# A change to a kernel

A Trainium2 kernel in Tile. Each change is traced through the code before it is run; then its result is given, and at the end why.

## The inputs

From the reference program:

~~~python
D_MODEL = 1024
BATCH = 1
SEQ = 512
DEPTH = 2
GRID_W = 64
CTX_LEN = 256
N_MIXERS = 3
N_HEADS = 16
N_KV_HEADS = 4
HEAD_DIM = 64
Q_PER_KV = N_HEADS // N_KV_HEADS
WINDOW = 128
ATTN_BLOCK = 128
ATTN_SCALE = HEAD_DIM ** -0.5
ROPE_BASE = 10000.0
ROPE_FREQS = HEAD_DIM // 4
CHUNK = 128
GMLP_WIDTH = D_MODEL
GMLP_GROUPS = 8
GMLP_GROUP_DIM = GMLP_WIDTH // GMLP_GROUPS
CONV_WIDTH = 3
N_EXPERTS = 16
N_EXPERT_GROUPS = 4
EXPERTS_PER_GROUP = N_EXPERTS // N_EXPERT_GROUPS
TOP_K = 2
D_EXPERT = 512
MOE_BLOCK = 128
ALPHA = (2 * DEPTH) ** 0.25
BETA = (8 * DEPTH) ** -0.25
LN_EPS = 1e-5
kernel_name = "hybrid_dit_interleaved_moe"
_drawn_inputs = setup_inputs
def setup_inputs(seed: int = 0) -> dict:
    key = jax.random.key(seed)
    keys = jax.random.split(key, 32)
    kgen = (keys[i] for i in range(32))
    D = D_MODEL
    def nrm(shape, scale):
        return jax.random.normal(next(kgen), shape, jnp.float32) * scale
    n_a = len(range(0, DEPTH, N_MIXERS))
    n_b = len(range(1, DEPTH, N_MIXERS))
    n_c = len(range(2, DEPTH, N_MIXERS))
    qkv_width = (N_HEADS + 2 * N_KV_HEADS) * HEAD_DIM
    return {
        "x": nrm((BATCH, SEQ, D), 1.0),
        "c": nrm((BATCH, D), 1.0),
        "ctx": nrm((BATCH, CTX_LEN, D), 1.0),
        "c_ctx": nrm((D,), 1.0),
        "w_mod": nrm((DEPTH, D, 6 * D), 0.5 * D ** -0.5),
        "b_mod": nrm((DEPTH, 6 * D), 0.02),
        "ln1_g": 1.0 + nrm((DEPTH, D), 0.02),
        "ln1_b": nrm((DEPTH, D), 0.02),
        "ln2_g": 1.0 + nrm((DEPTH, D), 0.02),
        "ln2_b": nrm((DEPTH, D), 0.02),
        "router_w": nrm((D, N_EXPERTS), D ** -0.5),
        "router_bias": nrm((N_EXPERTS,), 0.01),
        "moe_w1": nrm((DEPTH, N_EXPERTS, D, D_EXPERT), D ** -0.5),
        "moe_w3": nrm((DEPTH, N_EXPERTS, D, D_EXPERT), D ** -0.5),
        "moe_w2": nrm((DEPTH, N_EXPERTS, D_EXPERT, D), BETA * D_EXPERT ** -0.5),
        "a_w_qkv": nrm((n_a, D, qkv_width), D ** -0.5),
        "a_w_o": nrm((n_a, N_HEADS * HEAD_DIM, D), BETA * (N_HEADS * HEAD_DIM) ** -0.5),
        "a_sink": nrm((n_a, N_HEADS), 0.5),
        "b_w_in": nrm((n_b, D, 2 * GMLP_WIDTH), D ** -0.5),
        "b_b_in": nrm((n_b, 2 * GMLP_WIDTH), 0.02),
        "b_ln_g": 1.0 + nrm((n_b, GMLP_WIDTH), 0.02),
        "b_ln_b": nrm((n_b, GMLP_WIDTH), 0.02),
        "b_w_s": nrm((n_b, GMLP_GROUPS, CHUNK, CHUNK), 0.5 * CHUNK ** -0.5),
        "b_b_s": 1.0 + nrm((n_b, CHUNK, GMLP_GROUPS), 0.02),
        "b_w_out": nrm((n_b, GMLP_WIDTH, D), BETA * GMLP_WIDTH ** -0.5),
        "c_w_in": nrm((n_c, D, 3 * D), D ** -0.5),
        "c_w_conv": nrm((n_c, CONV_WIDTH, D), CONV_WIDTH ** -0.5),
        "c_w_out": nrm((n_c, D, D), BETA * D ** -0.5),
    }
def setup_inputs(seed=0):
    import zlib
    import numpy as np
    out = dict(_drawn_inputs(seed))
    spreads = {}
    factors = {'ctx': 5.907,
     'b_mod': 3.123,
     'a_sink': 64.0,
     'b_b_in': 8.0,
     'b_ln_g': 64.0,
     'b_ln_b': 64.0,
     'b_b_s': 38.935,
     'router_bias': 2.708}
    for name, (base, spread) in spreads.items():
        noise = np.random.default_rng([zlib.crc32(name.encode()), seed]).standard_normal(out[name].shape)
        drawn = base * np.exp(spread * noise) if base else spread * noise
        out[name] = jnp.asarray(drawn.astype(out[name].dtype))
    for name, factor in factors.items():
        out[name] = (out[name] * factor).astype(out[name].dtype)
    return out
~~~

## The kernel

This version passes the check below. Parts that the changes do not touch are left out, as marked.

~~~python
import math
from contextlib import ExitStack
import concourse.bass as bass
import concourse.tile as tile
from concourse import mybir
from concourse._compat import with_exitstack
F32 = mybir.dt.float32
F32R = mybir.dt.float32r
BF = mybir.dt.bfloat16
I32 = mybir.dt.int32
AF = mybir.ActivationFunctionType
OP = mybir.AluOpType
AX = mybir.AxisListType
ALPHA = 4.0 ** 0.25
EPS = 1e-5
D = 1024
T = 512
NT = 4
E = 16
NEG = -1.0e30
OOB = 16384.0
NS, NP, NU = 28, 12, 8
C_ID, C_COS, C_SIN, C_T16, C_PAIR, C_MISC, C_KEEP = 0, 128, 384, 640, 896, 912, 944
C_MP, C_MN, C_IOTA, C_TRI, C_SEL, C_SELX, C_END = 944, 1072, 1200, 1328, 1456, 1584, 1712
def make_consts():
# ... lines 26 to 37 left out
    sgn = np.tile(np.concatenate([-np.ones(16), np.ones(16)]), 2)[None, :]
# ... lines 39 to 43 left out
    a[:, C_SELX:C_SELX + 128] = (i % 32 == 16)[:, None]
    j = np.arange(16)
    a[:, C_T16:C_T16 + 256] = (j[None, :] <= j[:, None]).astype(np.float32).reshape(1, 256)
    j = np.arange(4)
    a[:, C_PAIR:C_PAIR + 16] = (j[None, :] < j[:, None]).astype(np.float32).reshape(1, 16)
    a[:, C_MISC] = i
    a[:, C_MISC + 1:C_MISC + 5] = j[None, :]
    a[:, C_MISC + 8:C_MISC + 24] = np.arange(16)[None, :]
    return a
@with_exitstack
def hybrid_kernel(ctx: ExitStack, tc: tile.TileContext, A, out, dbg=None, stop=None):
    nc = tc.nc
    dbg = dbg or {}
    V, SC, PE, GP, SP = nc.vector, nc.scalar, nc.tensor, nc.gpsimd, nc.sync
    cst = ctx.enter_context(tc.tile_pool(name="cst", bufs=1))
    S = ctx.enter_context(tc.tile_pool(name="s", bufs=NS))
    XP = ctx.enter_context(tc.tile_pool(name="xp", bufs=6))
    sm = ctx.enter_context(tc.tile_pool(name="sm", bufs=1))
    ps = ctx.enter_context(tc.tile_pool(name="ps", bufs=2, space=bass.MemoryType.PSUM))
    dr = ctx.enter_context(tc.tile_pool(name="dr", bufs=1, space=bass.MemoryType.DRAM))
    pass
    uid = [0]
    def nid():
        uid[0] += 1
        return uid[0]
    def slot(shape, dt=F32, nm="s"):
        return S.tile(shape, dt, name=f"{nm}{nid()}", tag="s")
    def xslot(shape, dt=F32, nm="x"):
        return XP.tile(shape, dt, name=f"{nm}{nid()}", tag="x")
    def pslot():
        return PP[0].tile([128, 640], F32, name=f"P{nid()}", tag="P")
    def hslot(shape, dt=F32, nm="h"):
        return PP[0].tile(shape, dt, name=f"{nm}{nid()}", tag="h")
    def uslot(shape, dt=F32, nm="u"):
        return PP[0].tile(shape, dt, name=f"{nm}{nid()}", tag="u")
    def psA():
        return ps.tile([128, 1024], F32, name=f"pa{nid()}", tag="A", bufs=2)
    def psB():
        return ps.tile([128, 512], F32, name=f"pb{nid()}", tag="B", bufs=2)
    def psT(dt=F32):
        return ps.tile([128, 512], dt, name=f"pt{nid()}", tag="T", bufs=2)
    def small(shape, dt=F32, nm="m", bufs=2):
        return sm.tile(shape, dt, name=f"{nm}_{nid()}", tag=nm, bufs=bufs)
    def tt2(shape, dt=F32, nm="t"):
        return sm.tile(shape, dt, name=f"{nm}_{nid()}", tag="t2", bufs=9)
    dump = lambda name, ap: SP.dma_start(dbg[name], ap) if name in dbg else None
    pieces = [("mod", 0, j) for j in range(16)]
    pieces += [("cT", 0), ("cT", 1)] + [("qkv", j) for j in range(4)]
    pieces += [("xT", j) for j in range(4)]
    pieces += [("qkv", j) for j in range(4, 12)]
    pieces += [("mod", 0, j) for j in range(16, 48)]
    pieces += [("mod", 1, j) for j in range(48)]
    pieces += [("wo", j) for j in range(8)]
    def moe_pieces(l):
        r = []
        for e in range(E):
            r += [("moe", l, e, j) for j in range(8)]
            if e:
                r += [("moe", l, e - 1, j) for j in range(8, 12)]
        return r + [("moe", l, E - 1, j) for j in range(8, 12)]
    pieces += moe_pieces(0)
    pieces += [("winv", j) for j in range(8)] + [("winu", j) for j in range(8)]
    pieces += [("ws",)] + [("wout", j) for j in range(8)]
    pieces += moe_pieces(1)
    pos = {p: i for i, p in enumerate(pieces)}
    KSPLIT = ("qkv", "wo", "moe", "winv", "winu", "wout")
    raws, pairs = {}, {}
    issued, nsplit = [0], [0]
    LS, LR = [4], [8]
    limit = [pos["moe", 0, E - 1, 11] + 1]
    def issue(n):
        while issued[0] < min(n, limit[0]):
            p = pieces[issued[0]]
            src = A[p[0]]
            for q in p[1:]:
                src = src[q]
            t = slot([128, 1024], F32, "raw")
            SP.dma_start(t, src)
            raws[p] = t
            issued[0] += 1
    def split(src):
        hi = slot([128, 1024], F32R, "wh")
        lo = slot([128, 1024], F32R, "wl")
        SC.copy(hi, src)
        V.tensor_sub(lo, src, hi.bitcast(F32))
        return hi, lo
    def ensure_split(n):
        while nsplit[0] < min(n, limit[0]):
            p = pieces[nsplit[0]]
            if p[0] not in KSPLIT:
                if nsplit[0] not in used:
                    return
            else:
                issue(nsplit[0] + 1)
                pairs[p] = split(raws[p])
            nsplit[0] += 1
    used = set()
    def raw(*p):
        i = pos[p]
        used.add(i)
        issue(i + 1)
        return raws[p]
    def hl(*p):
        ensure_split(pos[p] + 1)
        return pairs[p]
    def adv(*p):
        i = pos[p]
        issue(i + 1 + LR[0])
        ensure_split(i + 1 + LS[0])
        issue(i + 1 + LS[0] + LR[0])
    cc = cst.tile([128, C_KEEP], F32, name="cc")
    SC.dma_start(cc, A["consts"][:, :C_KEEP])
    ct = xslot([128, 1024], F32, "ct")
    SC.dma_start(ct[:, :C_END - C_KEEP], A["consts"][:, C_KEEP:])
    cvec = cst.tile([128, 16], F32, name="cvec")
    SC.dma_start(cvec, A["cvec"])
    bcol = cst.tile([128, 2, 32], F32, name="bcol")
    SC.dma_start(bcol, A["bcol"])
    sinkv = cst.tile([128, 16], F32, name="sinkv")
    SC.dma_start(sinkv, A["sink"].to_broadcast([128, 16]))
    rb = cst.tile([128, 16], F32, name="rb")
    SC.dma_start(rb, A["rbias"].to_broadcast([128, 16]))
    rw = cst.tile([128, 8, 16], F32, name="rw")
    SC.dma_start(rw, A["rw"])
    binu = cst.tile([128, 8], F32, name="binu")
    SC.dma_start(binu, A["binu"])
    lncol = cst.tile([128, 2, 4, 8], F32, name="lncol")
    SC.dma_start(lncol, A["lncol"])
    onesf = cst.tile([128, 128], F32, name="onesf")
    GP.memset(onesf, 1.0)
    idf = cc[:, C_ID:C_ID + 128]
    cs = cst.tile([128, 8, 32], F32, name="cs")
    SC.activation(cs[:, :, 0:16], cvec[:, 0:8, None].to_broadcast([128, 8, 16]), AF.Silu)
    SC.activation(cs[:, :, 16:32], cvec[:, 8:16, None].to_broadcast([128, 8, 16]), AF.Silu)
    sel2 = cst.tile([128, 2], F32R, name="sel2")
    V.tensor_copy(sel2[:, 0:1], ct[:, C_SEL - C_KEEP:C_SEL - C_KEEP + 1])
    V.tensor_copy(sel2[:, 1:2], ct[:, C_SELX - C_KEEP:C_SELX - C_KEEP + 1])
    idr = cst.tile([128, 128], F32R, name="idr")
    V.tensor_copy(idr, idf)
    idb = cst.tile([128, 128], BF, name="idb")
    V.tensor_copy(idb, idf)
    mk = cst.tile([128, 2, 128], BF, name="mk")
    V.tensor_copy(mk.rearrange("p a b -> p (a b)"), ct[:, C_MP - C_KEEP:C_MP - C_KEEP + 256])
    iotab = cst.tile([128, 128], BF, name="iotab")
    V.tensor_copy(iotab, ct[:, C_IOTA - C_KEEP:C_IOTA - C_KEEP + 128])
    trib = cst.tile([128, 128], BF, name="trib")
    V.tensor_copy(trib, ct[:, C_TRI - C_KEEP:C_TRI - C_KEEP + 128])
    onesb = cst.tile([128, 128], BF, name="onesb")
    V.memset(onesb, 1.0)
    selr = cst.tile([128, 128], F32R, name="selr")
    V.tensor_copy(selr, ct[:, C_SEL - C_KEEP:C_SEL - C_KEEP + 128])
    nsink = cst.tile([128, 16], F32, name="nsink")
    V.tensor_scalar(nsink, sinkv, -1.0, None, op0=OP.mult)
    mdr = dr.tile([8, D], F32, name="mdr")
    hdr = dr.tile([T, D], F32, name="hdr")
    zdr = [dr.tile([T, D], F32, name=f"zdr{l}") for l in range(2)]
    mcol = [cst.tile([128, 32, 2], F32, name=f"mcol{l}") for l in range(2)]
    gacc = {}
    def gemv(l, j):
# ... lines 203 to 207 left out
        for k in range(4):
            PE.matmul(p[32 * k:32 * k + 32, c0:c0 + 256], cs[:, (j % 2) * 4 + k, :], w[:, k * 256:(k + 1) * 256],
                      start=(j % 2 == 0), stop=(j % 2 == 1), skip_group_check=True)
        adv("mod", l, j)
        if j % 4 < 3:
# ... lines 213 to 218 left out
        if n in (0, 1, 2, 3, 6, 7, 8, 9):
            q = psT()
            for c in range(4):
                PE.matmul(q[:, 2 * c:2 * c + 2], ph[:, c * 128:(c + 1) * 128], sel2, start=(c == 0), stop=False,
                          skip_group_check=True)
                PE.matmul(q[:, 2 * c:2 * c + 2], pl[:, c * 128:(c + 1) * 128], sel2, start=False, stop=True,
                          skip_group_check=True)
            c0 = (n if n < 4 else n - 2) * 4
            m = mcol[l][:, c0:c0 + 4, :]
            V.tensor_tensor(m, q[:, 0:8].rearrange("p (c t) -> p c t", t=2),
                            bcol[:, l, c0:c0 + 4, None].to_broadcast([128, 4, 2]), op=OP.add)
            if n in (2, 3, 8, 9):
                V.tensor_scalar(m, m, 1.0, None, op0=OP.add)
        if n >= 4:
            q = psT()
            PE.matmul(q, selr, ph, start=True, stop=False)
            PE.matmul(q, selr, pl, start=False, stop=True)
            bm = tt2([1, 512], F32, "gb")
            SC.dma_start(bm, A["bmod"][l:l + 1, n * 512:(n + 1) * 512])
# ... lines 238 to 240 left out
            SC.dma_start(mdr[row:row + 1, (n % 2) * 512:(n % 2) * 512 + 512], r)
    def load_row(ap, nm="row", alloc=slot):
        t = alloc([128, D], F32, nm)
        SC.dma_start(t, ap.to_broadcast([128, D]))
        return t
    LS[0], LR[0] = 4, 14
    for j in range(16):
        gemv(0, j)
    dump("mcol", mcol[0][:, 0:16].rearrange("p a b -> p (a b)"))
    def hsplit(src, hi, lo, k, col, n):
        g, b = mcol[0][:, 8 + k, col:col + 1], mcol[0][:, k, col:col + 1]
        tmp = tt2([128, 512], F32, "ht")[:, :n]
        V.tensor_scalar(tmp, src, g, b, op0=OP.mult, op1=OP.add)
        SC.activation(hi, src, AF.Identity, bias=b, scale=g)
        V.tensor_sub(lo, tmp, hi.bitcast(F32))
    cT, hT = {}, {}
    att = ExitStack()
    PP = [att.enter_context(tc.tile_pool(name="ph", bufs=8))]
# ... lines 259 to 265 left out
    for j in range(4):
        hl("qkv", j)
    for a in range(4):
        xr = raw("xT", a)
        hi, lo = hslot([128, 2, 512], F32R, "hTh"), hslot([128, 2, 512], F32R, "hTl")
        for k in range(2):
            hsplit(xr[:, k * 512:(k + 1) * 512], hi[:, k, :], lo[:, k, :], a * 2 + k, 0, 512)
            hT[a * 2 + k] = (hi[:, k, :], lo[:, k, :])
        issue(pos["xT", a] + 1 + LR[0])
    def proj(p, h, i, w, c):
        r = slice(i * 128, (i + 1) * 128)
        for j in range(4):
            wh, wl = hl(w, 4 * c + j)
            for kk in range(2):
                k = 2 * j + kk
                hh, hlo = h[k]
                o = slice(kk * 512, kk * 512 + 512)
                PE.matmul(p, hh[:, r], wh[:, o], start=(k == 0), stop=False)
                PE.matmul(p, hh[:, r], wl[:, o], start=False, stop=False)
                PE.matmul(p, hlo[:, r], wh[:, o], start=False, stop=(k == 7))
    def rope(p, t, nh):
# ... lines 287 to 291 left out
        V.tensor_tensor(t1.rearrange("p (h d) -> p h d", d=64), p.rearrange("p (h d) -> p h d", d=64),
                        cosb[:, None, :].to_broadcast([128, nh, 64]), op=OP.mult)
        pv = p.rearrange("p (h a b i) -> p h a b i", a=2, b=2, i=16)
        tv = t2.rearrange("p (h a b i) -> p h a b i", a=2, b=2, i=16)
        sv = sinb.rearrange("p (a b i) -> p a b i", a=2, b=2)
        for b in range(2):
            V.tensor_tensor(tv[:, :, :, b, :], pv[:, :, :, 1 - b, :],
                            sv[:, None, :, b, :].to_broadcast([128, nh, 2, 16]), op=OP.mult)
        V.tensor_add(t1, t1, t2)
        return t1
# ... lines 302 to 306 left out
    def flush():
        while todo:
            todo.pop(0)()
# ... lines 310 to 323 left out
        V.tensor_tensor(kl, kv_, kh.bitcast(F32), op=OP.subtract)
        def tail():
            for s, src in ((0, kh), (1, kl)):
                pt = psT(F32R)
                for g in range(4):
                    PE.transpose(pt[:, g * 128:(g + 1) * 128], src[:, g].rearrange("p a d -> p (a d)"), idr)
                pv = pt.bitcast(F32).rearrange("p (g n) -> p g n", g=4)
                cp = SC.copy if s == 0 else V.tensor_copy
                if i < 4:
                    for b in range(2):
                        cp(kT[s][b][:, :, i * 128:(i + 1) * 128], pv[:, 2 * b:2 * b + 2])
                else:
                    cp(kTc[s][:, :, (i - 4) * 128:(i - 3) * 128], pv)
        todo.append(tail)
    LS[0], LR[0] = 4, 5
# ... lines 339 to 341 left out
    def gem(n):
        for _ in range(n):
            if nmod[0] < 96:
                gemv(nmod[0] // 48, nmod[0] % 48)
                nmod[0] += 1
# ... lines 347 to 358 left out
        def tail():
            for s in range(2):
                pt = psT(F32R)
                for h in range(4):
                    PE.transpose(pt[:, h * 128:(h + 1) * 128], qbs[s][:, h].rearrange("p a d -> p (a d)"), idr)
                (SC.copy if s == 0 else V.tensor_copy)(qT[c, t][:, s * 4:s * 4 + 4, :],
                                                       pt.bitcast(F32).rearrange("p (g n) -> p g n", g=4))
# ... lines 366 to 374 left out
    OT = {}
    LR[0] = 6
    def att_unit(t, p, prev):
# ... lines 378 to 381 left out
        P = {}
# ... lines 383 to 414 left out
        for _ in pv:
# ... lines 416 to 430 left out
            def mm(i=i, kb=kb, tl=tl):
                for a in range(2):
                    g = 2 * p + a
                    PE.matmul(po[a * 64:(a + 1) * 64, :], Vt[kb // 3][:, kb % 3, g * 64:(g + 1) * 64], tl[:, a, :],
                              start=(i == 0), stop=(i == nb - 1), skip_group_check=True)
# ... lines 436 to 444 left out
    PP[0] = att.enter_context(tc.tile_pool(name="pp", bufs=NP))
# ... lines 446 to 451 left out
    for _ in att_pv(*prev):
# ... lines 453 to 457 left out
    PP[0] = ctx.enter_context(tc.tile_pool(name="pu", bufs=NU))
    def ln_stats(z, w):
        st = small([128, 2, 6], F32, w + "st")
        for i in range(2):
            V.bn_stats(st[:, i, :], z[:, i * 512:(i + 1) * 512])
        return ln_rstd(st, w)
# ... lines 464 to 482 left out
    RT = {}
    def ln1_rows(l):
        ga = load_row(mdr[l * 4:l * 4 + 1, :], alloc=uslot)
        G = load_row(mdr[l * 4 + 2:l * 4 + 3, :], alloc=uslot)
        B = load_row(mdr[l * 4 + 1:l * 4 + 2, :], alloc=uslot)
        g1 = load_row(A["ln1_g"][l:l + 1, :], alloc=uslot)
        b1 = load_row(A["ln1_b"][l:l + 1, :], alloc=uslot)
        t = uslot([128, D], F32, "row")
        GP.tensor_mul(t, G, b1)
        GP.tensor_add(B, B, t)
        GP.tensor_add(B, B, b1)
        V.scalar_tensor_tensor(G, G, 1.0, g1, op0=OP.add, op1=OP.mult)
        SC.mul(g1, g1, ALPHA)
        SC.mul(b1, b1, ALPHA)
        gc = small([128, 8], F32, "gc", 1)
        bc = small([128, 8], F32, "bc", 1)
        V.tensor_mul(gc, mcol[l][:, 24:32, 0], lncol[:, l, 0, :])
        V.tensor_mul(bc, mcol[l][:, 24:32, 0], lncol[:, l, 1, :])
        V.tensor_add(bc, bc, mcol[l][:, 16:24, 0])
        rwg = small([128, 8, 16], F32, "rwg", 1)
        V.tensor_tensor(rwg, rw, gc[:, :, None].to_broadcast([128, 8, 16]), op=OP.mult)
        p = psT()
        for k in range(8):
            PE.matmul(p[:, 0:16], onesf, rwg[:, k, :], start=(k == 0), stop=(k == 7))
        q = psT()
        for k in range(8):
            PE.matmul(q[:, 0:16], bc[:, k:k + 1].to_broadcast([128, 128]), rw[:, k, :], start=(k == 0), stop=(k == 7))
        R = {}
        R["rwg"] = rwg
        R["se"] = small([128, 16], F32, "Rse", 1)
        R["be"] = small([128, 16], F32, "Rbe", 1)
        V.tensor_copy(R["se"], p[:, 0:16])
        V.tensor_copy(R["be"], q[:, 0:16])
        R["sel"] = small([128, 4, 16], BF, "Rsel", 1)
        R["aux"] = small([128, 4, 16, 8], BF, "Raux", 1)
        R["key"] = small([128, 4, 16], F32, "Rkey", 1)
        R["gw"] = small([128, 4, 16], F32, "Rgw", 1)
        R["gi"] = small([128, 16], I32, "Rgi", 1)
        R["g"] = small([128, 16], F32, "Rg", 1)
        GP.tensor_copy(R["aux"][:, :, :, 0], cc[:, C_MISC:C_MISC + 1, None].to_broadcast([128, 4, 16]))
        GP.tensor_copy(R["aux"][:, :, :, 1], cc[:, C_MISC + 1:C_MISC + 5, None].to_broadcast([128, 4, 16]))
        GP.memset(R["aux"][:, :, :, 2], 1.0)
        GP.memset(R["aux"][:, :, :, 6:8], 0.0)
        RT[l] = R
        return ga, g1, b1, G, B
# ... lines 528 to 537 left out
        ns = slice(n * 512, n * 512 + 512)
# ... lines 539 to 541 left out
        def logits():
            pt = psT()
            for k in range(4):
                PE.transpose(pt[:, k * 128:(k + 1) * 128], x[:, n * 512 + k * 128:n * 512 + (k + 1) * 128], idf)
            zt = tt2([128, 512], F32, "zt")
            SC.copy(zt, pt)
            for k in range(4):
                PE.matmul(lg[:, t * 16:(t + 1) * 16], zt[:, k * 128:(k + 1) * 128], RT[l]["rwg"][:, n * 4 + k, :],
                          start=(t + n + k == 0), stop=(n + k == 4), skip_group_check=True)
        return logits
    def route(l, s):
        R = RT[l]
# ... lines 554 to 557 left out
        def order(v, n, r, a, b):
            vj = v[:, :, None, :].to_broadcast([128, n, 4, 4])
            vi = v[:, :, :, None].to_broadcast([128, n, 4, 4])
            V.tensor_tensor(a, vj, vi, op=OP.is_equal)
            V.tensor_tensor(a, a, pair[:, None, :, :].to_broadcast([128, n, 4, 4]), op=OP.mult)
            V.tensor_tensor(b, vj, vi, op=OP.is_gt)
            V.tensor_add(a, a, b)
            V.tensor_reduce(r, a, axis=AX.X, op=OP.add)
        rank = small([128, 16, 4], F32, "rrk", 1)
        order(ss, 16, rank, tt2([128, 16, 4, 4], F32, "ra"), tt2([128, 16, 4, 4], F32, "rb"))
        w2 = small([128, 16, 4], F32, "rw2", 1)
        V.scalar_tensor_tensor(w2, rank, 1.5, ss, op0=OP.is_lt, op1=OP.mult)
        gs = small([128, 4, 4], F32, "rgs", 1)
        V.tensor_reduce(gs.rearrange("p t g -> p (t g)"), w2, axis=AX.X, op=OP.add)
        rg = small([128, 4, 4], F32, "rrg", 1)
        order(gs, 4, rg, tt2([128, 4, 4, 4], F32, "ra"), tt2([128, 4, 4, 4], F32, "rb"))
        win = small([128, 16], F32, "rwn", 1)
        V.tensor_scalar(win, rg.rearrange("p t g -> p (t g)"), 0.5, None, op0=OP.is_lt)
        sel = R["sel"].rearrange("p t (g e) -> p (t g) e", g=4)
        V.scalar_tensor_tensor(sel, rank, 1.5, win[:, :, None].to_broadcast([128, 16, 4]), op0=OP.is_lt, op1=OP.mult)
        pp = psB()[:, 0:64]
        for t in range(4):
            o = pp[:, t * 16:(t + 1) * 16]
            PE.matmul(o, trib, R["sel"][:, t, :], start=(t == 0), stop=(t == 0), skip_group_check=True)
            for a in range(t):
                PE.matmul(o, onesb, R["sel"][:, a, :], start=False, stop=(a == t - 1), skip_group_check=True)
        g = R["gw"]
        den = small([128, 4], F32, "rdn", 1)
        V.tensor_mul(g, s, R["sel"])
        V.tensor_reduce(den, g, axis=AX.X, op=OP.add)
        V.reciprocal(den, den)
        V.tensor_tensor(g, g, den[:, :, None].to_broadcast([128, 4, 16]), op=OP.mult)
        rest = small([128, 4, 16], F32, "rre", 1)
        V.tensor_copy(R["aux"][:, :, :, 3], g)
# ... lines 592 to 595 left out
        key = R["key"].rearrange("p t e -> p (t e)")
        V.scalar_tensor_tensor(key, pp, 1.0, R["sel"].rearrange("p t e -> p (t e)"), op0=OP.add, op1=OP.mult)
        V.tensor_scalar(key, key, -1.0, None, op0=OP.add)
    def slot_index(r, n, gi, g):
        ix = small([128, 8], F32, "six")[:, :n]
        iv = small([128, 8], F32, "siv")[:, :n]
        V.scalar_tensor_tensor(ix, r[:, :, 1], 128.0, r[:, :, 0], op0=OP.mult, op1=OP.add)
        V.tensor_scalar(iv, r[:, :, 2], -OOB, OOB, op0=OP.mult, op1=OP.add)
        V.tensor_add(gi, ix, iv)
        V.tensor_add(g, r[:, :, 3], r[:, :, 4])
        V.tensor_add(g, g, r[:, :, 5])
    def slots(l, e0, e1, eng=V):
        R = RT[l]
        n = e1 - e0
        p = psB()
        for i in range(n):
            for t in range(4):
                oh = small([128, 128], BF, "oh", 6)
                eng.tensor_scalar(oh, iotab, R["key"][:, t, e0 + i:e0 + i + 1], None, op0=OP.is_equal)
                PE.matmul(p[:, i * 8:i * 8 + 8], oh, R["aux"][:, t, e0 + i, :], start=(i == 0 and t == 0),
                          stop=(t == 3), skip_group_check=True)
        r = small([128, 6, 8], F32, "sr")[:, :n]
        V.tensor_copy(r.rearrange("p a b -> p (a b)"), p[:, :n * 8])
        slot_index(r, n, R["gi"][:, e0:e1], R["g"][:, e0:e1])
    last = [None]
    def gather(gi, xg=None):
        if xg is None:
            xg = uslot([128, D], F32, "xg")
        GP.memset(xg, 0.0)
        last[0] = GP.indirect_dma_start(out=xg, out_offset=None, in_=hdr,
                                        in_offset=bass.IndirectOffsetOnAxis(ap=gi, axis=0),
                                        bounds_check=T - 1, oob_is_err=False)
        return xg
    def to_xT(xg):
        xt = [uslot([128, 8, 128], F32R, "xt") for _ in range(2)]
        for a in range(2):
            pt = psT()
            for k in range(4):
                c = (a * 4 + k) * 128
                PE.transpose(pt[:, k * 128:(k + 1) * 128], xg[:, c:c + 128], idf)
            d = slice(a * 4, a * 4 + 4)
            pv = pt.rearrange("p (k n) -> p k n", k=4)
            SC.copy(xt[0][:, d, :], pv)
            V.tensor_sub(xt[1][:, d, :], pv, xt[0][:, d, :].bitcast(F32))
        return xt
    def gemm1(xt, get, adv):
        p = psA()
        for k in range(8):
            w = get(k)
            for a, b in ((0, 0), (0, 1), (1, 0)):
                for n in range(2):
                    ns = slice(n * 512, n * 512 + 512)
                    PE.matmul(p[:, ns], xt[a][:, k, :], w[b][:, ns], start=(k == 0 and a + b == 0),
                              stop=(k == 7 and a == 1))
            adv(k)
        return p
    def glu(p):
        s = tt2([128, 512], F32, "si")
        SC.activation(s, p[:, :512], AF.Silu)
        V.tensor_mul(s, s, p[:, 512:])
        return s
    def to_hT(s):
        pt = psT()
        for k in range(4):
            PE.transpose(pt[:, k * 128:(k + 1) * 128], s[:, k * 128:(k + 1) * 128], idf)
        hh = tt2([128, 512], F32R, "hh")
        hlo = tt2([128, 512], F32R, "hl")
        SC.copy(hh, pt)
        V.tensor_sub(hlo, pt, hh.bitcast(F32))
        return hh, hlo
    def scatter(l, py, g, gi, gf):
        ys = uslot([128, D], F32, "ys")
        for n in range(2):
            SC.mul(ys[:, n * 512:n * 512 + 512], py[n], g)
        GP.tensor_mul(ys, ys, gf)
        GP.indirect_dma_start(out=zdr[l], out_offset=bass.IndirectOffsetOnAxis(ap=gi, axis=0), in_=ys,
                              in_offset=None, bounds_check=T - 1, oob_is_err=False, compute_op=OP.add)
    def gemm2(ht, get, adv):
        py = [psB(), psB()]
        for k in range(4):
            w = get(8 + k)
            for a, b in ((0, 0), (0, 1), (1, 0)):
                for n in range(2):
                    PE.matmul(py[n], ht[a][:, k * 128:(k + 1) * 128], w[b][:, n * 512:n * 512 + 512],
                              start=(k == 0 and a + b == 0), stop=(k == 3 and a == 1))
            adv(8 + k)
        return py
    def moe(l, rest):
        R = RT[l]
        gf = load_row(mdr[l * 4 + 3:l * 4 + 4, :], alloc=xslot)
        slots(l, 0, 1)
        xg = gather(R["gi"][:, 0:1])
        slots(l, 1, 4)
        xt = to_xT(xg)
        pend = None
        LS[0], LR[0] = 6, 8
        def fin():
            e, ht = pend
            py = gemm2(ht, lambda j: hl("moe", l, e, j), lambda j: adv("moe", l, e, j))
            scatter(l, py, R["g"][:, e:e + 1], R["gi"][:, e:e + 1], gf)
        for e in range(E):
            if e + 1 < E:
                xg = gather(R["gi"][:, e + 1:e + 2])
                if e < 2:
                    with tc.issue_after(last[0].ins):
                        rest(2 * e, 2 * e + 2)
            p = gemm1(xt, lambda j: hl("moe", l, e, j), lambda j: adv("moe", l, e, j))
            s = glu(p)
            if e + 1 < E:
                xt = to_xT(xg)
            if e in (1, 5, 9):
                slots(l, e + 3, e + 7, GP)
            if e == 6:
                overflow_plan(l)
            if pend:
                fin()
            pend = (e, to_hT(s))
        fin()
        overflow(l, gf)
        limit[0] = len(pieces)
    def overflow_plan(l):
        R = RT[l]
        pp = psB()[:, :16]
        for t in range(4):
            PE.matmul(pp, onesb, R["sel"][:, t, :], start=(t == 0), stop=(t == 3))
        ov = small([128, 16], F32, "oov", 1)
        t1 = small([128, 16], F32, "ot1", 1)
        V.tensor_scalar(ov, pp, 128.5, None, op0=OP.is_gt)
        for lim in (256.5, 384.5):
            V.tensor_scalar(t1, pp, lim, None, op0=OP.is_gt)
            V.tensor_add(ov, ov, t1)
        cum = small([128, 16], F32, "ocum", 1)
        q = tt2([128, 16, 16], F32, "oq")
        V.tensor_tensor(q, cc[:, C_T16:C_T16 + 256].rearrange("p (a b) -> p a b", a=16),
                        ov[:, None, :].to_broadcast([128, 16, 16]), op=OP.mult)
        V.tensor_reduce(cum, q, axis=AX.X, op=OP.add)
        iota7 = cc[:, C_MISC + 8:C_MISC + 15]
        L = tt2([128, 7, 16], F32, "oL")
        V.tensor_tensor(L, cum[:, None, :].to_broadcast([128, 7, 16]), iota7[:, :, None].to_broadcast([128, 7, 16]),
                        op=OP.is_le)
        eb = small([128, 8], F32, "oeb", 1)
        jb = small([128, 8], F32, "ojb", 1)
        V.tensor_reduce(eb[:, 0:7], L, axis=AX.X, op=OP.add)
        V.tensor_scalar(eb[:, 0:7], eb[:, 0:7], 15.0, None, op0=OP.min)
        V.tensor_tensor(L, L, ov[:, None, :].to_broadcast([128, 7, 16]), op=OP.mult)
        V.tensor_reduce(jb[:, 0:7], L, axis=AX.X, op=OP.add)
        V.tensor_sub(jb[:, 0:7], iota7, jb[:, 0:7])
        V.tensor_scalar(jb[:, 0:7], jb[:, 0:7], 1.0, -128.0, op0=OP.add, op1=OP.mult)
        R["int"] = small([128, 8], I32, "oint", 1)
        V.tensor_copy(R["int"][:, 0:7], eb[:, 0:7])
        V.tensor_copy(R["int"][:, 7:8], cum[:, 15:16])
        V.tensor_tensor(L, cc[:, None, C_MISC + 8:C_MISC + 24].to_broadcast([128, 7, 16]),
                        eb[:, 0:7, None].to_broadcast([128, 7, 16]), op=OP.is_equal)
        Lb = L[:, None, :, :].to_broadcast([128, 4, 7, 16])
        kb = small([128, 4, 7], F32, "okb", 1)
        gb = small([128, 4, 7], F32, "ogb", 1)
        for dst, src in ((kb, R["key"]), (gb, R["gw"])):
            q = tt2([128, 4, 7, 16], F32, "obq")
            V.tensor_tensor(q, src[:, :, None, :].to_broadcast([128, 4, 7, 16]), Lb, op=OP.mult)
            V.tensor_reduce(dst, q, axis=AX.X, op=OP.add)
        V.tensor_tensor(kb, kb, jb[:, None, 0:7].to_broadcast([128, 4, 7]), op=OP.add)
        ab = small([128, 4, 7, 8], BF, "oab", 1)
        V.tensor_copy(ab[:, :, :, 0:3], R["aux"][:, :, 0:7, 0:3])
        V.memset(ab[:, :, :, 6:8], 0.0)
        for i in range(3):
            V.tensor_copy(ab[:, :, :, 3 + i], gb)
            if i < 2:
                V.tensor_sub(gb, gb, ab[:, :, :, 3 + i])
        p = psT()
        for b in range(7):
            for t in range(4):
                oh = small([128, 128], BF, "oh", 6)
                GP.tensor_scalar(oh, iotab, kb[:, t, b:b + 1], None, op0=OP.is_equal)
                PE.matmul(p[:, b * 8:b * 8 + 8], oh, ab[:, t, b, :], start=(b == 0 and t == 0), stop=(t == 3),
                          skip_group_check=True)
        r = small([128, 7, 8], F32, "osr", 1)
        V.tensor_copy(r.rearrange("p a b -> p (a b)"), p[:, :56])
        R["ogi"] = small([128, 7], I32, "ogi", 1)
        R["og"] = small([128, 7], F32, "og", 1)
        slot_index(r, 7, R["ogi"], R["og"])
    def overflow(l, gf):
        R = RT[l]
        why = "blocks past the first of an expert: their count and experts are bounded by the number of tokens"
        n = nc.values_load(R["int"][0:1, 7:8], min_val=0, max_val=7, skip_runtime_bounds_check_because=why)
        wr = {}
        xgs = [uslot([128, D], F32, "xo") for _ in range(2)]
        def fetch(b):
            ew = nc.values_load(R["int"][0:1, b:b + 1], engines=[mybir.EngineType.SP], min_val=0, max_val=E - 1,
                                skip_runtime_bounds_check_because=why)
            for j in range(12):
                wr[b, j] = slot([128, 1024], F32, "raw")
                SP.dma_start(wr[b, j], A["moe"][l, bass.ds(ew, 1), j].rearrange("a p n -> (a p) n"), cond=n > b)
        def block(b):
            xg = xgs[b % 2]
            xt = uslot([128, 8, 128], F32, "xt")
            for a in range(2):
                pt = psT()
                for k in range(4):
                    c = (a * 4 + k) * 128
                    PE.transpose(pt[:, k * 128:(k + 1) * 128], xg[:, c:c + 128], idf)
                (SC.copy if a else V.tensor_copy)(xt[:, a * 4:a * 4 + 4, :], pt.rearrange("p (k n) -> p k n", k=4))
            if b < 6:
                gather(R["ogi"][:, b + 1:b + 2], xgs[1 - b % 2])
            p = psA()
            for k in range(8):
                for i in range(2):
                    ns = slice(i * 512, i * 512 + 512)
                    PE.matmul(p[:, ns], xt[:, k, :], wr[b, k][:, ns], start=(k == 0), stop=(k == 7))
            s = glu(p)
            pt = psT()
            for k in range(4):
                PE.transpose(pt[:, k * 128:(k + 1) * 128], s[:, k * 128:(k + 1) * 128], idf)
            ht = tt2([128, 512], F32, "hh")
            SC.copy(ht, pt)
            py = [psB(), psB()]
            for k in range(4):
                for i in range(2):
                    PE.matmul(py[i], ht[:, k * 128:(k + 1) * 128], wr[b, 8 + k][:, i * 512:i * 512 + 512],
                              start=(k == 0), stop=(k == 3))
            scatter(l, py, R["og"][:, b:b + 1], R["ogi"][:, b:b + 1], gf)
        gather(R["ogi"][:, 0:1], xgs[0])
        fetch(0)
        for b in range(7):
            if b < 6:
                fetch(b + 1)
            with tc.If(n > b):
                block(b)
    def mix_out(l, name, X, lh):
        ga, g1, b1, G, B = ln1_rows(l)
        for j in range(8):
            hl(name, j)
        LS[0], LR[0] = 0, 8
        s = small([128, 4, 16], F32, "rs", 1)
        lg = psB()[:, 0:64]
        st = small([128, 4, 2, 6], F32, "ast", 1)
        for n in range(2):
            for t in range(4):
                f = out_half(l, name, n, lh, X[t], ga, t, lg)
                V.bn_stats(st[:, t, n, :], X[t][:, n * 512:(n + 1) * 512])
                f()
                if n:
                    x = X[t]
                    rstd, nmr = ln_rstd(st[:, t], "a")
                    SC.activation(x, x, AF.Identity, bias=nmr, scale=rstd)
                    h = uslot([128, D], F32, "h")
                    V.tensor_mul(h, x, G)
                    (V if t == 3 else GP).tensor_add(h, h, B)
                    SC.dma_start(hdr[t * 128:(t + 1) * 128, :], h)
                    def sig(t=t, rstd=rstd, nmr=nmr):
                        R = RT[l]
                        u = small([128, 16], F32, "ru")
                        V.scalar_tensor_tensor(u, R["se"], nmr, R["be"], op0=OP.mult, op1=OP.add)
                        V.scalar_tensor_tensor(u, lg[:, t * 16:(t + 1) * 16], rstd, u, op0=OP.mult, op1=OP.add)
                        SC.activation(s[:, t, :], u, AF.Sigmoid)
                    sig()
            adv(name, 4 * n + 3)
        route(l, s)
        def rest(t0, t1):
            for t in range(t0, t1):
                GP.tensor_mul(X[t], X[t], g1)
                GP.tensor_add(X[t], X[t], b1)
                GP.dma_start(zdr[l][t * 128:(t + 1) * 128, :], X[t])
                dump(f"x{2 * l + 1}_{t}", X[t])
        return rest
    X = [xslot([128, D], F32, "x") for _ in range(4)]
    for t in range(4):
        SC.dma_start(X[t], A["x"][t])
    rest = mix_out(0, "wo", X, lambda t, c, s: OT[t, c // 4][:, s, (c % 4) * 128:(c % 4 + 1) * 128])
    if stop == "mix0": return
    moe(0, rest)
    g2 = load_row(A["ln2_g"][0:1, :], alloc=uslot)
    b2 = load_row(A["ln2_b"][0:1, :], alloc=uslot)
    binv = load_row(A["binv"], alloc=uslot)
    lng = load_row(A["blng"], alloc=uslot)
    lnb = load_row(A["blnb"], alloc=uslot)
    gc = small([128, 8], F32, "gc2", 1)
    bc = small([128, 8], F32, "bc2", 1)
    V.tensor_mul(gc, mcol[1][:, 8:16, 0], lncol[:, 0, 2, :])
    V.tensor_mul(bc, mcol[1][:, 8:16, 0], lncol[:, 0, 3, :])
    V.tensor_add(bc, bc, mcol[1][:, 0:8, 0])
    gT = [(slot([128, 2, 512], F32R, "gh"), slot([128, 2, 512], F32R, "gl")) for _ in range(4)]
    X = []
    gk = {k: (gT[k // 2][0][:, k % 2, :], gT[k // 2][1][:, k % 2, :]) for k in range(8)}
    vv = [slot([128, D], F32, "v") for t in range(4)]
    def pre(t):
        x = xslot([128, D], F32, "x")
        SP.dma_start(x, zdr[0][t * 128:(t + 1) * 128, :])
        rstd, nmr = ln_stats(x, "b")
        SC.activation(x, x, AF.Identity, bias=nmr, scale=rstd)
        ts = slice(t * 128, (t + 1) * 128)
        for a in range(2):
            pt = psT()
            for k in range(4):
                c = (a * 4 + k) * 128
                PE.transpose(pt[:, k * 128:(k + 1) * 128], x[:, c:c + 128], idf)
            tmp = tt2([128, 512], F32, "ht")
            for k in range(4):
                kk = a * 4 + k
                V.tensor_scalar(tmp[:, k * 128:(k + 1) * 128], pt[:, k * 128:(k + 1) * 128], gc[:, kk:kk + 1],
                                bc[:, kk:kk + 1], op0=OP.mult, op1=OP.add)
            for b in range(2):
                hi, lo = gT[a * 2 + b]
                tv = tmp[:, b * 256:(b + 1) * 256].rearrange("p (k n) -> p k n", k=2)
                SC.copy(hi[:, :, ts], tv)
                V.tensor_sub(lo[:, :, ts], tv, hi[:, :, ts].bitcast(F32))
        GP.tensor_mul(x, x, g2)
        GP.tensor_add(x, x, b2)
        dump(f"x2_{t}", x)
        X.append(x)
    def vhalf(t, n):
        ns = slice(n * 512, n * 512 + 512)
        p = psB()
        proj(p, gk, t, "winv", n)
        v = vv[t][:, ns]
        V.tensor_add(v, p, binv[:, ns])
        SC.activation(v, v, AF.Gelu_apprx_tanh)
    def vnorm(t):
        v = vv[t]
        rstd, nmr = ln_stats(v, "c")
        SC.activation(v, v, AF.Identity, bias=nmr, scale=rstd)
        V.tensor_mul(v, v, lng)
        V.tensor_add(v, v, lnb)
    issue(pos["winv", 7] + 1)
    for t in range(4):
        pre(t)
    for j in range(8):
        hl("winv", j)
    for t in range(4):
        vhalf(t, 0)
    LS[0], LR[0] = 0, 4
    adv("winv", 7)
    for t in range(4):
        vhalf(t, 1)
        vnorm(t)
    if stop == "layer0": return
    bsr = load_row(A["bs"], alloc=uslot)
    wsr = raw("ws")
    LS[0], LR[0] = 2, 4
    gated = []
    for f in range(8):
        wh, wl = hl("winu", f)
        p = psB()
        for k in range(8):
            ws = slice(k * 128, k * 128 + 128)
            PE.matmul(p, wh[:, ws], gk[k][0], start=(k == 0), stop=False)
            PE.matmul(p, wh[:, ws], gk[k][1], start=False, stop=False)
            PE.matmul(p, wl[:, ws], gk[k][0], start=False, stop=(k == 7))
        adv("winu", f)
        uT = tt2([128, 512], F32, "uT")
        SC.activation(uT, p, AF.Gelu_apprx_tanh, bias=binu[:, f:f + 1])
        p = psT()
        for t in range(4):
            PE.matmul(p[:, t * 128:(t + 1) * 128], vv[t][:, f * 128:(f + 1) * 128],
                      wsr[:, f * 128:(f + 1) * 128], start=(t == 0), stop=(t == 3), skip_group_check=True)
        tm = tt2([128, 512], F32, "sg")
        V.tensor_tensor(tm.rearrange("p (t n) -> p t n", t=4), p.rearrange("p (t n) -> p t n", t=4),
                        bsr[:, None, f * 128:(f + 1) * 128].to_broadcast([128, 4, 128]), op=OP.add)
        V.tensor_mul(tm, tm, uT)
        gp = slot([128, 2, 512], F32R, "gp")
        SC.copy(gp[:, 0, :], tm)
        V.tensor_sub(gp[:, 1, :], tm, gp[:, 0, :].bitcast(F32))
        gated.append(gp)
    rest = mix_out(1, "wout", X, lambda t, c, s: gated[c][:, s, t * 128:(t + 1) * 128])
    if stop == "mix1": return
    moe(1, rest)
    g2 = load_row(A["ln2_g"][1:2, :], alloc=uslot)
    b2 = load_row(A["ln2_b"][1:2, :], alloc=uslot)
    for t in range(4):
        x = slot([128, D], F32, "o")
        SP.dma_start(x, zdr[1][t * 128:(t + 1) * 128, :])
        rstd, nmr = ln_stats(x, "b")
        SC.activation(x, x, AF.Identity, bias=nmr, scale=rstd)
        eng = GP if t < 2 else V
        eng.tensor_mul(x, x, g2)
        eng.tensor_add(x, x, b2)
        SP.dma_start(out[0, t * 128:(t + 1) * 128, :], x)
def host_arrays(inputs):
    import numpy as np
    g = {k: np.asarray(v) for k, v in inputs.items() if not k.startswith("c_w_")}
    r = {}
    c = np.ascontiguousarray
    r["x"] = c(g["x"][0].reshape(4, 128, D))
    r["xT"] = c(g["x"][0].T.reshape(4, 2, 128, T).transpose(0, 2, 1, 3).reshape(4, 128, 1024))
    r["cT"] = c(g["ctx"][0].T.reshape(2, 4, 128, 256).transpose(0, 2, 1, 3).reshape(2, 128, 1024))
    r["cvec"] = c(np.concatenate([g["c"][0].reshape(8, 128).T, g["c_ctx"].reshape(8, 128).T], 1))
    w = g["w_mod"].reshape(2, 2, 4, 128, 24, 256).transpose(0, 4, 1, 3, 2, 5)
    r["mod"] = c(w.reshape(2, 48, 128, 1024))
    r["bmod"] = c(g["b_mod"])
    r["bcol"] = c(g["b_mod"].reshape(2, 6, 8, 128)[:, [0, 1, 3, 4]].reshape(2, 32, 128).transpose(2, 0, 1))
    ln = np.stack([g["ln1_g"], g["ln1_b"], g["ln2_g"], g["ln2_b"]], 1)
    r["lncol"] = c(ln.reshape(2, 4, 8, 128).transpose(3, 0, 1, 2))
    for n in ("ln1_g", "ln1_b", "ln2_g", "ln2_b"):
        r[n] = c(g[n])
    r["rw"] = c(g["router_w"].reshape(8, 128, 16).transpose(1, 0, 2))
    r["rbias"] = c(g["router_bias"].reshape(1, 16))
    r["sink"] = c(g["a_sink"].reshape(1, 16))
    w = g["a_w_qkv"][0].reshape(4, 2, 128, 3, 512)[:, :, :, [2, 0, 1]]
    r["qkv"] = c(w.transpose(3, 0, 2, 1, 4).reshape(12, 128, 1024))
    w = g["a_w_o"][0].reshape(2, 2, 4, 64, 1024).transpose(0, 2, 1, 3, 4).reshape(4, 2, 128, 2, 512)
    r["wo"] = c(w.transpose(3, 0, 2, 1, 4).reshape(8, 128, 1024))
    moe = np.empty((2, E, 12, 128, 1024), np.float32)
    moe[:, :, :8, :, :512] = g["moe_w1"].reshape(2, E, 8, 128, 512)
    moe[:, :, :8, :, 512:] = g["moe_w3"].reshape(2, E, 8, 128, 512)
    moe[:, :, 8:] = g["moe_w2"].reshape(2, E, 4, 128, 1024)
    r["moe"] = moe
    w = g["b_w_in"][0].reshape(8, 128, 2048)
    r["winu"] = c(w[:, :, :1024].reshape(8, 128, 8, 128).transpose(2, 1, 0, 3).reshape(8, 128, 1024))
    r["winv"] = c(w[:, :, 1024:].reshape(4, 2, 128, 2, 512).transpose(3, 0, 2, 1, 4).reshape(8, 128, 1024))
    r["binu"] = c(g["b_b_in"][0, :1024].reshape(8, 128).T)
    r["binv"] = c(g["b_b_in"][:, 1024:])
    r["blng"] = c(g["b_ln_g"])
    r["blnb"] = c(g["b_ln_b"])
    r["ws"] = c(g["b_w_s"][0].transpose(2, 0, 1).reshape(128, 1024))
    r["bs"] = c(g["b_b_s"][0].T.reshape(1, 1024))
    r["wout"] = c(g["b_w_out"][0].reshape(4, 2, 128, 2, 512).transpose(3, 0, 2, 1, 4).reshape(8, 128, 1024))
    r["consts"] = make_consts()
    return r
def kernel(**inputs):
    import concourse.bacc as _bacc
    from concourse.bass_utils import run_bass_kernel_spmd as _run
    nc = _bacc.Bacc("TRN2", target_bir_lowering=False, num_devices=1)
    arrays = host_arrays(inputs)
    A = {k: nc.dram_tensor("in_" + k, a.shape, mybir.dt.from_np(a.dtype), kind="ExternalInput").ap()
         for k, a in arrays.items()}
    out = nc.dram_tensor("out_x", (1, T, D), F32, kind="ExternalOutput").ap()
    with tile.TileContext(nc, schedule_with_timeline_sim=True) as tc:
        hybrid_kernel(tc, A, out)
    r = _run(nc, [{"in_" + k: a for k, a in arrays.items()}], core_ids=[0])
    return r.results[0]["out_x"]
~~~

## The check

Each version is built for the chip and then run in the instruction-level simulator with its race detector on. The run must end, and the outputs must be finite and agree with the reference within bounds. A version can fail by a data race, a semaphore race, a deadlock, NaN or inf, wrong values, a read of memory that it has not written, or a refusal by the build. The simulator fills memory that was never written with NaN and refuses most reads of bytes that still belong to an earlier tile. Tile gives a tile its slot at its first write; tiles of one tag take their slots in the order in which the code first writes them, while other ready work may be reordered; a deadlock over slots is found when the kernel is built.

## Change 1, to the kernel above

~~~diff
--- before.py
+++ after.py
@@ -167,6 +167,9 @@
     SC.dma_start(rw, A["rw"])
     binu = cst.tile([128, 8], F32, name="binu")
     SC.dma_start(binu, A["binu"])
+    binv = []
+    gcol = cst.tile([128, 16], F32, name="gcol")
+    SC.dma_start(gcol, A["gcol"])
     lncol = cst.tile([128, 2, 4, 8], F32, name="lncol")
     SC.dma_start(lncol, A["lncol"])
     onesf = cst.tile([128, 128], F32, name="onesf")
@@ -688,7 +691,7 @@
         slots(l, 1, 4)
         xt = to_xT(xg)
         pend = None
-        LS[0], LR[0] = 6, 8
+        LS[0], LR[0] = 2, 20
         def fin():
             e, ht = pend
             py = gemm2(ht, lambda j: hl("moe", l, e, j), lambda j: adv("moe", l, e, j))
@@ -704,15 +707,18 @@
             if e + 1 < E:
                 xt = to_xT(xg)
             if e in (1, 5, 9):
-                slots(l, e + 3, e + 7, GP)
-            if e == 6:
+                slots(l, e + 3, e + 7)
+            if e == 10:
                 overflow_plan(l)
             if pend:
                 fin()
             pend = (e, to_hT(s))
         fin()
+        limit[0] = len(pieces)
+        if l == 0:
+            issue(pos["winv", 7] + 1)
+            binv.append(load_row(A["binv"], alloc=uslot))
         overflow(l, gf)
-        limit[0] = len(pieces)
     def overflow_plan(l):
         R = RT[l]
         pp = psB()[:, :16]
@@ -815,11 +821,14 @@
             scatter(l, py, R["og"][:, b:b + 1], R["ogi"][:, b:b + 1], gf)
         gather(R["ogi"][:, 0:1], xgs[0])
         fetch(0)
-        for b in range(7):
-            if b < 6:
-                fetch(b + 1)
-            with tc.If(n > b):
-                block(b)
+        fetch(1)
+        with tc.If(n > 0):
+            block(0)
+            for b in range(1, 7):
+                if b < 6:
+                    fetch(b + 1)
+                with tc.If(n > b):
+                    block(b)
     def mix_out(l, name, X, lh):
         ga, g1, b1, G, B = ln1_rows(l)
         for j in range(8):
@@ -863,23 +872,23 @@
     rest = mix_out(0, "wo", X, lambda t, c, s: OT[t, c // 4][:, s, (c % 4) * 128:(c % 4 + 1) * 128])
     if stop == "mix0": return
     moe(0, rest)
+    X = [xslot([128, D], F32, "x") for _ in range(4)]
+    for t in range(4):
+        SP.dma_start(X[t], zdr[0][t * 128:(t + 1) * 128, :])
     g2 = load_row(A["ln2_g"][0:1, :], alloc=uslot)
     b2 = load_row(A["ln2_b"][0:1, :], alloc=uslot)
-    binv = load_row(A["binv"], alloc=uslot)
-    lng = load_row(A["blng"], alloc=uslot)
-    lnb = load_row(A["blnb"], alloc=uslot)
+    for j in range(4):
+        hl("winv", j)
     gc = small([128, 8], F32, "gc2", 1)
     bc = small([128, 8], F32, "bc2", 1)
     V.tensor_mul(gc, mcol[1][:, 8:16, 0], lncol[:, 0, 2, :])
     V.tensor_mul(bc, mcol[1][:, 8:16, 0], lncol[:, 0, 3, :])
     V.tensor_add(bc, bc, mcol[1][:, 0:8, 0])
     gT = [(slot([128, 2, 512], F32R, "gh"), slot([128, 2, 512], F32R, "gl")) for _ in range(4)]
-    X = []
     gk = {k: (gT[k // 2][0][:, k % 2, :], gT[k // 2][1][:, k % 2, :]) for k in range(8)}
     vv = [slot([128, D], F32, "v") for t in range(4)]
     def pre(t):
-        x = xslot([128, D], F32, "x")
-        SP.dma_start(x, zdr[0][t * 128:(t + 1) * 128, :])
+        x = X[t]
         rstd, nmr = ln_stats(x, "b")
         SC.activation(x, x, AF.Identity, bias=nmr, scale=rstd)
         ts = slice(t * 128, (t + 1) * 128)
@@ -901,24 +910,20 @@
         GP.tensor_mul(x, x, g2)
         GP.tensor_add(x, x, b2)
         dump(f"x2_{t}", x)
-        X.append(x)
     def vhalf(t, n):
         ns = slice(n * 512, n * 512 + 512)
         p = psB()
         proj(p, gk, t, "winv", n)
         v = vv[t][:, ns]
-        V.tensor_add(v, p, binv[:, ns])
+        V.tensor_add(v, p, binv[0][:, ns])
         SC.activation(v, v, AF.Gelu_apprx_tanh)
     def vnorm(t):
         v = vv[t]
         rstd, nmr = ln_stats(v, "c")
         SC.activation(v, v, AF.Identity, bias=nmr, scale=rstd)
-        V.tensor_mul(v, v, lng)
-        V.tensor_add(v, v, lnb)
-    issue(pos["winv", 7] + 1)
     for t in range(4):
         pre(t)
-    for j in range(8):
+    for j in range(4, 8):
         hl("winv", j)
     for t in range(4):
         vhalf(t, 0)
@@ -930,6 +935,13 @@
     if stop == "layer0": return
     bsr = load_row(A["bs"], alloc=uslot)
     wsr = raw("ws")
+    p = psA()
+    for n in range(2):
+        PE.matmul(p[:, n * 512:n * 512 + 512], onesf, wsr[:, n * 512:n * 512 + 512], start=True, stop=True)
+    bs = uslot([128, D], F32, "bs")
+    for f in range(8):
+        fs = slice(f * 128, f * 128 + 128)
+        V.scalar_tensor_tensor(bs[:, fs], p[:, fs], gcol[:, 8 + f:9 + f], bsr[:, fs], op0=OP.mult, op1=OP.add)
     LS[0], LR[0] = 2, 4
     gated = []
     for f in range(8):
@@ -948,8 +960,9 @@
             PE.matmul(p[:, t * 128:(t + 1) * 128], vv[t][:, f * 128:(f + 1) * 128],
                       wsr[:, f * 128:(f + 1) * 128], start=(t == 0), stop=(t == 3), skip_group_check=True)
         tm = tt2([128, 512], F32, "sg")
-        V.tensor_tensor(tm.rearrange("p (t n) -> p t n", t=4), p.rearrange("p (t n) -> p t n", t=4),
-                        bsr[:, None, f * 128:(f + 1) * 128].to_broadcast([128, 4, 128]), op=OP.add)
+        V.scalar_tensor_tensor(tm.rearrange("p (t n) -> p t n", t=4), p.rearrange("p (t n) -> p t n", t=4),
+                               gcol[:, f:f + 1], bs[:, None, f * 128:(f + 1) * 128].to_broadcast([128, 4, 128]),
+                               op0=OP.mult, op1=OP.add)
         V.tensor_mul(tm, tm, uT)
         gp = slot([128, 2, 512], F32R, "gp")
         SC.copy(gp[:, 0, :], tm)
@@ -1003,8 +1016,7 @@
     r["winv"] = c(w[:, :, 1024:].reshape(4, 2, 128, 2, 512).transpose(3, 0, 2, 1, 4).reshape(8, 128, 1024))
     r["binu"] = c(g["b_b_in"][0, :1024].reshape(8, 128).T)
     r["binv"] = c(g["b_b_in"][:, 1024:])
-    r["blng"] = c(g["b_ln_g"])
-    r["blnb"] = c(g["b_ln_b"])
+    r["gcol"] = c(np.concatenate([g["b_ln_g"][0].reshape(8, 128).T, g["b_ln_b"][0].reshape(8, 128).T], 1))
     r["ws"] = c(g["b_w_s"][0].transpose(2, 0, 1).reshape(128, 1024))
     r["bs"] = c(g["b_b_s"][0].T.reshape(1, 1024))
     r["wout"] = c(g["b_w_out"][0].reshape(4, 2, 128, 2, 512).transpose(3, 0, 2, 1, 4).reshape(8, 128, 1024))
~~~

### Trace

1. The hunks, in order.
 - Constants: `binv = []`; new `gcol` [128,16] in `cst`, loaded from `A["gcol"]`.
 - `moe`: `LS[0], LR[0]` goes from 6, 8 to 2, 20 (tag "s").
 - `moe`: `slots` drops `GP` and so uses V; `overflow_plan` moves from e == 6 to e == 10.
 - `moe`: `limit[0] = len(pieces)` moves ahead of `overflow`; for l == 0 the eight "winv" raws (tag "s") and the `binv` row (tag "u") are also issued there.
 - `overflow`: `fetch(1)` leaves the loop; blocks nest in `tc.If(n > 0)`, with fetches 2..6 (b + 1 for b = 1..5) inside it.
 - Layer 1 start: X (tag "x") is loaded up front; four `hl("winv", j)` come before gT; `lng` and `lnb` are removed.
 - `vhalf` uses `binv[0]`; `vnorm` loses gain and bias.
 - gMLP: a psA column sum of `wsr`, a new `bs` row (tag "u"), and a fused multiply-add.
 - Host: "gcol" replaces "blng" and "blnb".

2. gcol. The host builds two [128,8] transposes joined on axis 1, so [128,16], under the key "gcol". Columns 0..7 are gain and 8..15 bias, with channel f*128+p at partition p. The DMA fills all of it before any read. The tile costs 64 bytes a partition, small growth. No remaining line reads `blng` or `blnb`. Closed.

3. Does LR = 20 overrun NS = 28 in the expert loop? `adv` for piece i does `issue(i+21)`, `ensure_split(i+3)`, `issue(i+23)`.
 - First trip, i = 0: piece 0's pair (2) and raws 1..20 (20) make 22. Splitting 1 takes two more, 24, then frees its raw, 23; splitting 2 peaks at 25 and leaves 24. Issuing to 23 adds raws 21 and 22: 26.
 - Middle trip: on entry pairs i, i+1 (4) and raws i+2..i+21 (20) make 24. The split of i+2 peaks at 26, falls to 25, and the new raw makes 26, less once pair i goes.
 - Last trip: `limit[0]` caps issue at the layer's last MoE piece.
 The consumption order, gemm1 of e then gemm2 of e-1, matches `moe_pieces`. The count stays within 28, and every wait is on a tile whose readers come earlier in the code.

4. slots on V, and the later plan. `tensor_scalar` with a [128,1] fp32 pointer into bf16 is legal on the Vector engine, and both operands are in SBUF. At e = 9 `slots` fills experts 12..15; `overflow_plan` at e = 10 reads `key`, `gw`, `aux` and `sel`, all written by `route`. `R["int"]`, `ogi` and `og` are written before `overflow` reads them. No fault here.

5. Now tag "s" at the end of `moe(0)`. `limit[0]` had held issue at `pos["moe", 0, 15, 11] + 1`, so `issue(pos["winv", 7] + 1)` issues winv 0..7: eight tiles named raw, each written by `SP.dma_start(t, src)`. The MoE pairs are released as the last `fin` matmuls finish, so they can be counted as zero here.
 Who last reads the winv raws? Only `split`, through `SC.copy(hi, src)` and `V.tensor_sub(lo, src, ...)`. No `ensure_split` follows the raised limit until `hl("winv", j)` after `moe(0, rest)` returns. The eight tiles are therefore live across the whole of `overflow`.

6. `overflow(0)` then runs `fetch(0)`: 12 more tiles, 8 + 12 = 20. `fetch(1)`: 12 more, 32 in total. NS is 28. The first eight tiles of `fetch(1)` fill slots 21..28; the ninth, `wr[1, 8]`, has none. `cond=n > b` only predicates the transfer at run time; each tile is still first written by that instruction and still takes a slot.

7. Can anything free a slot before `wr[1, 8]` is written? The candidates are:
 - `wr[0, *]`: its readers are the matmuls of `block(0)`, in `with tc.If(n > 0)`.
 - `wr[1, *]`: its readers are in `block(1)`, inside the same outer If.
 - winv raws: their readers are the splits after `overflow`. Each split first writes a "wh" and a "wl" tile of tag "s", later in code order than fetch(1) and fetches 2..6, so it cannot be pulled ahead of `wr[1, 8]`.

8. Could the If be scheduled ahead of the four unplaced fetches, letting `block(0)` free slots? The If is a discrete unit whose instructions do not interleave with those outside. It holds `block(1)`, which reads `wr[1, 8..11]`, and `fetch(2)`, whose tag "s" tiles must be first written after those of `fetch(1)`. So the If needs `wr[1, 8]` before it, and `wr[1, 8]` needs a slot that only the If, or a split after it, releases. That is a cycle, independent of data.

9. Is 28 really exceeded, or was the earlier arrangement equally full? Before the change no winv raws existed at this point: `fetch(0)` and `fetch(1)` took 24 of 28, and `block(0)` stood in an If of its own, with `fetch(2)` outside and after it. The added eight tiles, with `fetch(2)` nested in the same unit, close the loop. In layer 1 the `l == 0` guard skips the issue, so 24 fit there.

10. The remaining places, briefly.
 - The `binv` row takes one of eight "u" slots; with two `xo`, one `xt` and one `ys` that is five in `overflow`.
 - X takes four of six "x" slots; `gf`, in another, is last read inside `overflow`.
 - The psA sum uses two separate banks, one start/stop matmul each, with fp32 `onesf` and `wsr`.
 - In `scalar_tensor_tensor` only `p` is in PSUM; gain and bias are per-partition channel scalars. The algebra holds: gain times the mixed v, plus bias times the column sum of `wsr`, plus `bsr`. On trip f = 7 the bias column is 15, in range.

11. Weighing. The slot cycle is certain on every schedule and is met while the kernel is being built, before any value or race could show. Nothing in the other hunks fails earlier. The forecast is a deadlock over tag "s" at `fetch(1)` in layer 0. The partly hidden helpers do not touch this count, except that a long-lived "s" tile in one of them would only make it tighter.

Verdict before the run: it deadlocks (chance of passing: 4 in 100).

### Result

The version deadlocked.

~~~text
DeadlockException: Deadlock detected!
Tile raw1779_7457 (needed by I-7458, InstDMACopy from kernel.py::793) is waiting for a slot of tag 's' of pool 's' (bufs=28); all of that tag's slots are held by raw1748_7380, raw1749_7382, raw1750_7384, raw1751_7386, raw1752_7388, raw1753_7390, raw1754_7392, raw1755_7394, raw1759_7414, raw1760_7416, raw1761_7418, raw1762_7420, raw1763_7422, raw1764_7424, raw1765_7426, raw1766_7428, raw1767_7430, raw1768_7432, raw1769_7434, raw1770_7436, raw1771_7441, raw1772_7443, raw1773_7445, raw1774_7447, raw1775_7449, raw1776_7451, raw1777_7453, raw1778_7455.
If the tiles on a line above must be live at the same time, raise bufs= for their tag or give some of them another tag.
  line 1033, in kernel: with tile.TileContext(nc, schedule_with_timeline_sim=True) as tc:
~~~

## Trying a fix

Steps 5 to 8 found this: `raw1748` to `raw1755` are the winv raws, `raw1759` to `raw1778` the fetched tiles, and `raw1779` is `wr[1, 8]`. With 24 fetch slots of 28, only four winv raws may precede `overflow`; the rest must follow it.

~~~diff
--- before.py
+++ after.py
@@ -717,5 +717,5 @@
         limit[0] = len(pieces)
         if l == 0:
-            issue(pos["winv", 7] + 1)
+            issue(pos["winv", 3] + 1)
             binv.append(load_row(A["binv"], alloc=uslot))
         overflow(l, gf)
@@ -878,4 +878,5 @@
     g2 = load_row(A["ln2_g"][0:1, :], alloc=uslot)
     b2 = load_row(A["ln2_b"][0:1, :], alloc=uslot)
+    issue(pos["winv", 7] + 1)
     for j in range(4):
         hl("winv", j)
~~~

Four winv raws plus 24 fetched tiles fill exactly 28 slots, and `block(0)` can free the twelve that `fetch(2)` needs. After `overflow`, eight raws are live; splitting, `gT` and `vv` again reach at most 28. The count has no spare slot, and it relies on tiles fetched outside the outer If being released inside it. That release is the main remaining risk, since the first deadlock stopped the build before it was tested. Chance of passing: 80 in 100.

The patched version deadlocked.

~~~text
DeadlockException: Deadlock detected!
Tile xt1779_7458 (needed by I-7457, BassTileConditionalBlock from kernel.py::825) is waiting for a slot of tag 'u' of pool 'pu' (bufs=8); only 2 of that tag's slots are held (by row1752_7388, xo1753_7397), but this control-flow block can't start until as many are free as its body uses.
If the tiles on a line above must be live at the same time, raise bufs= for their tag or give some of them another tag.
  line 1034, in kernel: with tile.TileContext(nc, schedule_with_timeline_sim=True) as tc:
~~~

### A second try, on top of the first

The first fault is gone: the `s` wait no longer shows, and the nesting faults that it hid appear. The outer `tc.If(n > 0)` must start with the `u` slots that its body uses free. Held are 2 of 8, the `binv` row and `xgs[0]`, leaving 6; the body writes `xgs[1]` and, over seven blocks, seven `xt` and seven `ys`, 15 tiles. Likely it cycles through all 8 slots, so 6 never suffice. Tag `s` has the same slip: `fetch(2)` to `fetch(6)` put 60 tiles in the body while all 28 slots are held outside it. The change's nested loop set this off. A repair has to let slots return between blocks; more `u` slots would leave `s` stuck. Un-nesting the loop serves both tags, keeping `fetch(1)` ahead and each later fetch outside its If.

~~~diff
--- before.py
+++ after.py
@@ -825,9 +825,9 @@
         with tc.If(n > 0):
             block(0)
-            for b in range(1, 7):
-                if b < 6:
-                    fetch(b + 1)
-                with tc.If(n > b):
-                    block(b)
+        for b in range(1, 7):
+            if b < 6:
+                fetch(b + 1)
+            with tc.If(n > b):
+                block(b)
     def mix_out(l, name, X, lh):
         ga, g1, b1, G, B = ln1_rows(l)
~~~

Each If now first writes at most `xt`, `ys` and, in the first, `xgs[1]`, so `u` peaks at five with the `binv` row. For `s`, four winv raws and two fetched sets fill 28; `block(0)` ends before `fetch(2)` needs its twelve. This is the passing version's block order with four more raws. The risk is the exact fit of 28, there and again at `vv`, and a value or race fault not yet reached. Chance of passing: 86 in 100.

The patched version passed the check.

The pass confirms the un-nested blocks; that version was not run on a chip. It cures the fault but gives up the outer If and issues four winv raws later. That cut looks unneeded: "only four winv raws may precede" should not hold once `block(0)` has its own If, because that If reads no tile of `fetch(1)` and can free the twelve slots of `fetch(0)`. "`block(0)` can free the twelve that `fetch(2)` needs" was false while both shared the outer If.

## Why change 1 failed

By the description of Tile, an If is scheduled as one unit. Code in it can therefore free nothing for a tile that has to be placed before the If starts. Before the change, `block(0)` stood in an If of its own, wrote no "s" tile and read of that tag only `wr[0, *]`, so it could go ahead of fetches that had no slot yet.

The second run's message gives a further rule: a control-flow block cannot start until as many slots of a tag are free as its body uses, where slots that its own tiles already hold, like those of `wr[0, *]` for `block(0)`, count as free. Fewer early winv raws satisfy the first rule and leave the second broken, because all seven blocks and five fetches still form one body.

Giving each block its own `with tc.If(n > b)`, with the later fetches outside, meets both rules: each body asks for few "u" slots and no "s" slot, and slots return between blocks. That cures the fault for the check.

On a chip. The build stops while the instructions are being ordered, so no program exists and nothing reaches a chip.

The trace in hindsight. The forecast of a deadlock over tag "s" at `fetch(1)` was right, and steps 6 to 8 decided it. One side remark is false: step 4 says that `route` wrote all that `overflow_plan` reads, but the columns it takes from `aux`, `R["aux"][:, :, 0:7, 0:3]`, are written in `ln1_rows`. That also runs earlier, so the step's conclusion stands.

Step 9 gives the eight added tiles a share in closing the loop, and the loop first reported does need both them and the nesting. The second run deadlocks over tag "u" with only four, so the nesting also fails without that loop. For the same reason step 9's count of 24 in layer 1 does not show that the outer If could start there. Step 10 counts five live "u" tiles, which does not measure what the outer If asks for before it starts. The holders first listed are all raws, which confirms step 5's count of the MoE pairs as zero. The patched version also passes with step 3's prefetch depth and step 10's column sum, though a pass does not itself confirm the count of 26.

To carry over. When blocks are merged under one `tc.If` while tiles of a shared tag are prefetched ahead of it, count the tiles live before the If and check that the readers which free slots are not in the same unit as a reader of a tile still waiting for one. For any `tc.If`, prefetched tiles or not, check for each tag that the slots which the whole body asks for can be free when the If has to start.
